# A change to a kernel

A Trainium2 kernel in raw Bass. Each change is traced through the code before it is run; then its result is given, and at the end why.

## The inputs

From the reference program:

~~~python
D_MODEL = 1024
BATCH = 1
SEQ = 128
DEPTH = 1
DEC_BATCH = 1
DEC_SEQ = 1024
PAST_LEN = 128
GRID_W = 64
D_MIX = D_MODEL
D_HY = D_MIX // 2
D_ML = D_MIX - D_HY
ML_HEADS = 4
ML_HD = D_ML // ML_HEADS
CHUNK = 128
HY_BANDS = 16
HY_EMB = 2 * HY_BANDS + 1
HY_FFN = 64
HY_DECAY_TARGET = 1e-2
HY_FAST_DECAY_PCT = 0.3
HY_SLOW_DECAY_PCT = 1.5
HY_MIN_DECAY = math.log(HY_DECAY_TARGET) / HY_SLOW_DECAY_PCT
HY_MAX_DECAY = math.log(HY_DECAY_TARGET) / HY_FAST_DECAY_PCT
D_FF = 2816
N_GATES = 4 * ML_HEADS
N_IN = 3 * D_HY + 4 * D_ML + N_GATES
N_MOD = 6 * D_MODEL
EPS = 1e-6
F32 = jnp.float32
kernel_name = 'hyena_mlstm_prefix_diffusion_step'
~~~

The reference program's inputs, by name, type and shape:

~~~text
x_prompt: float32 [1, 128, 1024]
x_sample: float32 [1, 1024, 1024]
state_mlstm_C: float32 [1, 1, 2, 4, 128, 128]
state_mlstm_n: float32 [1, 1, 2, 4, 128]
state_mlstm_m: float32 [1, 1, 2, 4]
c: float32 [1, 1024]
c_ctx: float32 [1024]
ada_w: float32 [1, 1024, 6144]
ada_b: float32 [1, 6144]
norm_mix_w: float32 [1, 1024]
w_in: float32 [1, 1024, 3600]
b_gate: float32 [1, 16]
hy_conv_w: float32 [1, 3, 1536]
hy_conv_b: float32 [1, 1536]
hy_filt_w1: float32 [1, 33, 64]
hy_filt_b1: float32 [1, 64]
hy_filt_w2: float32 [1, 64, 64]
hy_filt_b2: float32 [1, 64]
hy_filt_w3: float32 [1, 64, 64]
hy_filt_b3: float32 [1, 64]
hy_filt_w4: float32 [1, 64, 1024]
hy_freq: float32 [1, 64]
hy_bias: float32 [1, 512]
ml_conv_w: float32 [1, 3, 1024]
ml_conv_b: float32 [1, 1024]
ml_norm_w: float32 [1, 512]
w_out: float32 [1, 1024, 1024]
norm_ffn_w: float32 [1, 1024]
ffn_w_up: float32 [1, 1024, 5632]
ffn_conv_w: float32 [1, 3, 3, 5632]
ffn_conv_b: float32 [1, 5632]
ffn_w_down: float32 [1, 2816, 1024]
final_norm_w: float32 [1024]
~~~

## The kernel

This version passes the check below. Parts that the changes do not touch are left out, as marked.

~~~python
import math
from contextlib import ExitStack
import numpy as np
import concourse.bass as bass
from concourse import mybir
F32 = mybir.dt.float32
F32R = mybir.dt.float32r
ALU = mybir.AluOpType
ACT = mybir.ActivationFunctionType
P = 128
D = 1024
KD = D // P
LS, LP = 1024, 128
T = LS + LP
NB, BW = 3, 384
assert NB * BW == T
DH = 512
CH = DH // P
HEADS, HD = 4, 128
DFF = 2816
JF = DFF // P
QOFF, KOFF, VOFF, OOFF, GOFF = 3 * DH, 4 * DH, 5 * DH, 6 * DH, 7 * DH
W_IN_UNITS = [DH, DH + 256, 2 * DH, 2 * DH + 256, 0, 256] + [QOFF + 256 * i for i in range(8)]
EPS = 1e-6
UNIT = 2048
NT = T // P
ROWS = 64
PK = HEADS * NT
# ... lines 29 to 47 left out
def positions(L):
# ... lines 49 to 53 left out
    deltas = np.abs(lin(dmin, dmax, DH))
    decay = np.exp((-t * deltas[None, :]).astype(np.float64)).astype(np.float32)
    return z, decay
def constants():
    zs, ds = positions(LS)
    zp, dp = positions(LP)
    zT = np.zeros((P, DH + LP))
    zT[0:33] = np.concatenate([zs[0:DH], zp], 0).T
    zT[64:97, 0:DH] = zs[DH:].T
# ... lines 63 to 70 left out
    for kt in range(2):
        rows = slice(P * kt, P * kt + P)
        for a in range(2):
            for r in range(4):
                for b in range(2):
                    fwd_units[kt, :, a, r, b, :] = turn[a][r][rows, P * b:P * b + P].T
# ... lines 77 to 81 left out
    prompt = np.stack([c.T, sn.T, c * (2.0 / 256), sn * (2.0 / 256)], 1).reshape(P, 4 * P)
# ... lines 83 to 111 left out
    def load(self, sp, u, src, view=None):
# ... lines 113 to 131 left out
def load_forward(sp, ring, io, u, at=0):
# ... lines 133 to 138 left out
def load_w_out(sp, ring, io, u, at=0):
    ring.load(sp, at + u, io["w_out"][0, :, 256 * u:256 * u + 256].rearrange("(k p) c -> p k c", p=P), lambda r: cols(r, 256))
def weigh_rows(nc, mem, raw, done):
    for h in range(HEADS):
# ... lines 143 to 225 left out
WT = T + GAP
# ... lines 227 to 236 left out
def project_and_hyena(nc, io, mem, dram, x, h_hi, h_lo, stage, first_memory, last_out):
# ... lines 238 to 241 left out
    with Phase(nc, "hyf") as mid:
        vs = mid.sb("v_spectrum", [P, 8, DH // 2])
        cross = mid.sb("cross", [P, 8, DH // 2])
        ks = mid.sb("k_spectrum", [P, 8, DH // 2])
        v_hi = mid.sb("v_hi", [P, NT, DH], F32R)
        v_lo = mid.sb("v_lo", [P, NT, DH], F32R)
        c_hi = mid.sb("c_hi", [P, UNIT // 2], F32R)
        c_lo = mid.sb("c_lo", [P, UNIT // 2], F32R)
    with Phase(nc, "hyi") as late:
        i_hi = late.sb("i_hi", [P, 2, UNIT], F32R)
        i_lo = late.sb("i_lo", [P, 2, UNIT], F32R)
        y_hi = late.sb("y_hi", [P, 2 * DH], F32R)
        y_lo = late.sb("y_lo", [P, 2 * DH], F32R)
        y_raw = late.sb("y_raw", [P, 2 * DH])
        even = late.sb("even", [P, CH, DH])
        conv_p = late.sb("conv_p", [P, DH])
        value = late.sb("value", [P, T])
        x0 = late.sb("x0", [P, 2, T])
# ... lines 260 to 262 left out
    with Phase(nc, "proj") as ph:
# ... lines 264 to 328 left out
        rows_out = ph.sem("scan_rows_out")
# ... lines 330 to 333 left out
        ends, after, starts = chunks[:, 0:2, :], chunks[:, 2, :], chunks[:, 3, :]
        start, end, wc, m0 = (small[:, i:i + 1] for i in range(4))
        DIRS = (slice(0, PK), slice(64, 64 + PK))
        ROWS_OF = (slice(0, HEADS), slice(32, 32 + HEADS))
        def in_time(a, d):
            return a if d == 0 else a[:, ::-1]
        def packed(row):
            return row.rearrange("h (c t) -> (h c) t", t=P)
# ... lines 342 to 436 left out
        def by_two(a):
            return a[:].rearrange("p a c -> p (a c)").rearrange("p (t c) -> p t c", c=DH)
        blk = ph.block()
        @blk.sync
        def _(sp):
# ... lines 442 to 446 left out
            def store(n):
# ... lines 448 to 450 left out
                if k == "tokens":
# ... lines 452 to 456 left out
                    sp.dma_start(dram[name][3 * b:3 * b + 3, :, off:off + 256].rearrange("t p c -> p t c"),
# ... lines 458 to 467 left out
                dst = dram[k][b % CH]
                sp.dma_start(dst[:, 0:LS], src[:, 0:LS]).then_inc(sem, 16)
                sp.dma_start(dst[:, LS:T], src[:, PROMPT]).then_inc(sem, 16)
            def load_spectrum(kt):
                if kt < 0:
                    sp.wait_ge(gated, CH)
                    sp.dma_start(by_two(ks)[:, 0:2], dram["kt_prompt"]).then_inc(k_in, 16)
                else:
                    sp.wait_ge(folded, kt + 1)
                    sp.dma_start(ks[:], dram["kt"][kt]).then_inc(k_in, 16)
            def store_spectrum(kt):
                sp.wait_ge(folded, kt + 2)
                if kt < 0:
                    sp.dma_start(dram["yp"], by_two(vs)[:, 0:2]).then_inc(spectrum_out, 16)
                else:
                    sp.dma_start(dram["ys"][kt], tiles(kt)[0][:]).then_inc(spectrum_out, 16)
# ... lines 484 to 492 left out
            def load_y(g):
                if g == 0:
                    sp.wait_ge(sums_done, 9)
                    sp.wait_ge(spectrum_out, 16)
                    sp.dma_start(y_raw[:].rearrange("p (t c) -> p t c", c=DH), dram["yp"]).then_inc(y_in, 16)
                    return
                sp.wait_ge(spectrum_out, 16 * 5)
                sp.wait_ge(y_lo_done, g)
                p, c = (g - 1) // CH, (g - 1) % CH
                dst = y_raw[:].rearrange("p (k a c) -> p k a c", k=2, a=4)
                for kt in range(2):
                    src = dram["ys"][2 * kt + c // 2]
                    sp.dma_start(dst[:, kt], src[:, 4 * p:4 * p + 4, (c % 2) * P:(c % 2 + 1) * P]).then_inc(y_in, 16)
            def load_block(c):
                if c:
                    sp.wait_ge(finished, c)
                if c >= 2:
                    sp.wait_ge(y_out, 16 * (c - 1))
                for n in (hv_items[c], x0_items[c]):
                    s = count(n, *STORED) - 1
                    sp.wait_ge(stored[s % ST], 32 * (s // ST + 1))
                sp.dma_start(value[:], dram["hv"][c]).then_inc(v_in, 16)
                sp.dma_start(x0[:, c % 2, :], dram["x0"][c]).then_inc(v_in, 16)
            def store_block(c):
                if c >= CH:
                    return
                sp.wait_ge(finished, c + 1)
                sp.dma_start(dram["y"][c], x0[:, c % 2, :]).then_inc(y_out, 16)
            def gate_transfers(n):
                if n == 3:
                    sp.wait_ge(evac, count(2, "gates", "tokens"))
                    for i in range(2):
                        for d in range(2):
                            p0 = 64 * i + 32 * d
                            sp.dma_start(dram["gate_rows"][i, d], mem["gates"][p0:p0 + HEADS, :]).then_inc(gates_out, 16)
                if n == 22:
                    sp.wait_ge(gates_out, 64)
                    sp.wait_ge(rows_clear, 3)
                    for i, dst in enumerate((gi, gf)):
                        for d in range(2):
                            sp.dma_start(dst[DIRS[d], :], packed(dram["gate_rows"][i, d])).then_inc(gates_in, 16)
                    for d in range(2):
                        sp.dma_start(m0[ROWS_OF[d], :], io["state_mlstm_m"][0, 0, d].rearrange("(h o) -> h o", o=1)).then_inc(m0_in, 16)
                if n == 26:
                    sp.wait_ge(gate_max, 1)
                    for d in range(2):
                        last = (P - 1) * (1 - d)
                        for i, src in enumerate((g_max, g_b)):
                            sp.dma_start(dram["chunk_ends"][i, d].rearrange("(p o) -> p o", o=1), src[DIRS[d], last:last + 1])\
                              .then_inc(ends_out, 16)
                    sp.wait_ge(ends_out, 64)
                    for d in range(2):
                        for i in range(2):
                            sp.dma_start(ends[ROWS_OF[d], i, :], dram["chunk_ends"][i, d].rearrange("(h c) -> h c", c=NT))\
                              .then_inc(ends_in, 16)
                if n == 28:
                    sp.wait_ge(starts_made, 1)
                    for d in range(2):
                        sp.dma_start(dram["chunk_starts"][d].rearrange("(h c) -> h c", c=NT), starts[ROWS_OF[d], :])\
                          .then_inc(starts_out, 16)
                    sp.wait_ge(starts_out, 32)
                    for d in range(2):
                        sp.dma_start(start[DIRS[d], :], dram["chunk_starts"][d].rearrange("(p o) -> p o", o=1)).then_inc(starts_in, 16)
                if n == 31:
# ... lines 557 to 563 stand in the diff
                sp.wait_ge(c_lo_done, max(1, h - 1))
                half = slice(UNIT // 2 * ((h - 1) % 2), UNIT // 2 * ((h - 1) % 2) + UNIT // 2)
                sp.dma_start(constant_raw(h), io["k_fwd"][(h - 1) // 4][:, half]).then_inc(c_in[constant_kind(h)], 16)
            for n in range(len(items)):
                u = items[n][2]
                if n in (13, 15):
                    load_constants(5 if n == 13 else 6)
                if n == first_item(u):
                    if u + 2 < len(units):
                        weights_ready(sp, u + 1)
                        c0 = units[u + 2]
                        sp.dma_start(cols(raw(u + 2), 256), io["w_in"][0, :, c0:c0 + 256].rearrange("(k p) c -> p k c", p=P))\
                          .then_inc(loaded, 16)
                if n == 4:
                    sp.dma_start(constant_raw(0), io["k_prompt"]).then_inc(c_in[0], 16)
                if n == 9:
                    load_spectrum(-1)
                if n == 10:
                    load_constants(1)
                    load_constants(2)
                if n in (11, 19):
                    store_spectrum((n - 13) // 2)
                if n == 11:
                    load_spectrum(0)
                if n == 19:
                    load_inverse(0)
                    load_y(0)
                if n in (21, 22):
                    load_inverse(n - 20)
                if 21 <= n <= 28:
                    load_y(n - 20)
                if n == 27:
                    weights_ready(sp, 13)
                    sp.wait_ge(i_lo_done, 3)
                    for i in range(2):
                        sp.dma_start(cols(mem["w_raw"][:, i, :], 256), io["w_out"][0, :, 256 * i:256 * i + 256]
                                     .rearrange("(k p) c -> p k c", p=P)).then_inc(w_out_in, 16)
                if n > 26:
                    store_block(n - 27)
                if 26 <= n < 30:
                    load_block(n - 26)
                gate_transfers(n)
                if kind(n) in STORED:
                    store(n)
                if n in (13, 15, 17):
                    kt = (n - 13) // 2
                    store_spectrum(kt)
                    load_spectrum(kt + 1)
            sp.wait_ge(rows_out, 16 * 6)
            sp.wait_ge(w_out_in, 32)
            sp.wait_ge(y_out, 16 * CH)
            total = count(len(items) - 1, *STORED) - ST
            for i in range(ST):
                sp.wait_ge(stored[i], 32 * ((total - i + ST - 1) // ST))
        @blk.gpsimd
        def _(pool):
            nc.gpsimd.memset(gw[:], 0.0).then_inc(gw_zero, 1)
            nc.gpsimd.memset(gb[:], 0.0).then_inc(gw_zero, 1)
            def split_unit_lo(u):
                pool.wait_ge(w_hi_done, u)
                dst = mem["w_lo"][:, split_at(u), :]
                nc.gpsimd.tensor_tensor(dst, raw(u), mem["w_hi"][:, split_at(u), :].bitcast(F32), ALU.subtract)\
                  .then_inc(w_lo_done, 1)
            for n in range(CHUNKS):
                if lo_splitter(n) == "pool":
                    split_chunk_lo(nc.gpsimd, n)
                if n == 18:
                    split_unit_lo(1)
            pool.wait_ge(gw_hi, 1)
            nc.gpsimd.tensor_tensor(gl[:], gw[:], gh[:].bitcast(F32), ALU.subtract).then_inc(gw_lo, 1)
            def split_constants_lo(h):
                pool.wait_ge(c_hi_done, h + 1)
                n = constant_width(h)
                nc.gpsimd.tensor_tensor(c_lo[:, 0:n], constant_raw(h), c_hi[:, 0:n].bitcast(F32), ALU.subtract).then_inc(c_lo_done, 1)
            def constants_between(n, i):
                what, r = part_at(n, i)
                if what == "prompt":
                    split_constants_lo(1)
                if what == "sums" and r < 7:
                    split_constants_lo(r + 2)
            for n in range(len(items)):
                u = items[n][2]
                if n == 10:
                    split_constants_lo(0)
                constants_between(n, 0)
                if n == 21:
                    pool.wait_ge(sums_done, 9)
                    for a in (gi, gf, small):
                        nc.gpsimd.memset(a[:], 0.0).then_inc(rows_clear, 1)
                if kind(n) == "k":
                    pool.wait_ge(silued, count(n, "q", "k"))
                    nc.gpsimd.tensor_scalar(stage_of(n), stage_of(n), HD ** -0.5, 0.0, ALU.mult, ALU.add).then_inc(scaled, 1)
                if n == last_item(u) and u + 2 < len(units):
                    split_unit_lo(u + 2)
                constants_between(n, 2)
            pool.wait_ge(w_out_hi, 1)
            nc.gpsimd.tensor_tensor(mem["w_lo"][:, 1, :], mem["w_raw"][:, 1, :], mem["w_hi"][:, 1, :].bitcast(F32), ALU.subtract)
        @blk.tensor
        def _(pe):
            def norm_chunk(n):
                g, k = n // KD, n % KD
                if n >= 2:
                    pe.wait_ge(full_done, n - 1)
                for i, t in enumerate(GROUPS[g]):
                    last = nc.tensor.transpose(ps[:, 6 + n % 2, i * P:(i + 1) * P], x[:, t, k * P:(k + 1) * P], mem["ident"][:])
                last.then_inc(turned, 1)
            def block_pieces(n, w_hi, w_lo, pieces, chunks):
                out = product_at(n)
                return product(nc, [out[:, a:z] for a, z in pieces], w_hi, w_lo, lambda k, i: h_hi[:, k, pieces[i][0]:pieces[i][1]],
                               lambda k, i: h_lo[:, k, pieces[i][0]:pieces[i][1]], chunks,
                               first=chunks[0] == 0, last=chunks[-1] == KD - 1)
            def weights(n):
# ... lines 676 to 704 left out
            def sums(h):
# ... lines 706 to 718 left out
                on = slice(half * (DH // 2), (half + 1) * (DH // 2))
                for i in range(2):
                    for q in range(2):
                        r = residue(sine, i, q)
                        last = product(nc, [ps[:, 6 + i, q * (DH // 2):(q + 1) * (DH // 2)]], lambda t: ch[:, 2 * r + t, :],
# ... lines 724 to 726 left out
            def transform_back(g):
# ... lines 728 to 736 left out
                if g == 0:
                    yh, yl = (a[:].rearrange("p (t c) -> p t c", c=DH) for a in (y_hi, y_lo))
# ... lines 739 to 792 left out
        def _(act):
# ... lines 794 to 881 left out
            for n in range(len(items)):
# ... lines 883 to 894 left out
                if k == "gates":
                    out = product_at(n)
                    nc.scalar.activation(mem["gates"][:, 0:LS], out[:, 0:LS], ACT.Identity, bias=gb[:, 0:1])
                    nc.scalar.activation(mem["gates"][:, LS:T], out[:, PROMPT], ACT.Identity, bias=gb[:, 0:1]).then_inc(evac, 1)
# ... lines 899 to 922 left out
        def _(dve):
# ... lines 924 to 997 left out
            def finish(c):
# ... lines 999 to 1006 left out
                step.do(stt(out=value[:, LS:T], in0=conv_p[:, c * P:(c + 1) * P], scalar=gain_p, in1=value[:, LS:T],
# ... lines 1008 to 1044 left out
            def gate_parts(n):
# ... lines 1046 to 1051 left out
                if n == 25:
# ... lines 1053 to 1058 left out
                    for d, on in enumerate(DIRS):
# ... lines 1060 to 1062 left out
                    for d, on in enumerate(DIRS):
# ... lines 1064 to 1080 left out
                if n == 29:
# ... lines 1082 to 1085 left out
                    for d, on in enumerate(DIRS):
# ... lines 1087 to 1122 left out
FW = DH + LP
def modulation_and_taps(nc, io, mem, k_hi, k_lo):
# ... lines 1125 to 1128 left out
    with Phase(nc, "filt") as ph:
# ... lines 1130 to 1134 left out
        w4 = ph.sb("w4", [P, 2 * DH])
        w4_pm = ph.sb("w4_pm", [P, 2, DH])
# ... lines 1137 to 1141 left out
        summed = ph.sb("summed", [P, 2, 2, DH])
        largest = ph.sb("largest", [P, DH])
        decay = ph.sb("decay", [P, 2, DH])
        size = ph.sb("size", [P, 2, 2, DH])
        arg, turns = (size[:].rearrange("p a b c -> p (a b c)")[:, i * FW:(i + 1) * FW] for i in range(2))
        absum = ph.sb("absum", [P, 2, DH])
# ... lines 1148 to 1151 left out
        rows_in = ph.sem("rows_in")
# ... lines 1153 to 1206 left out
        def positions_of(j):
            if j == NT - 1:
                return 0, slice(DH, FW)
# ... lines 1210 to 1215 left out
        def _(sp):
# ... lines 1217 to 1228 left out
            for p in range(PARTS):
# ... lines 1230 to 1236 left out
                if p == 2:
                    sp.wait_ge(zeroed, 1)
                    for dst, src in loads:
                        sp.dma_start(dst, src).then_inc(rows_in, 16)
# ... lines 1241 to 1243 left out
        def _(pool):
# ... lines 1245 to 1248 left out
            a, b = w4[:, 0:DH], w4[:, DH:2 * DH]
# ... lines 1250 to 1263 left out
        def _(pe):
# ... lines 1265 to 1301 left out
            for layer in range(1, 3):
                mlp_layer(layer)
                if layer == 2:
                    pe.wait_ge(rows_in, 16 * n_rows)
# ... lines 1306 to 1462 left out
def filter_spectra(nc, io, mem, dram, x_hi, x_lo, norm, stage):
    STEPS4 = [(kt, half) for kt in range(2) for half in range(2)]
    HC2 = DH // 2
    with Phase(nc, "kt") as ph:
# ... lines 1467 to 1479 left out
        prompt = stage[:, 0, 0:2 * DH].rearrange("p (a c) -> p a c", a=2)
# ... lines 1481 to 1487 left out
        def _(sp):
# ... lines 1489 to 1494 left out
            sp.dma_start(dram["kt_prompt"], prompt).then_inc(prompt_out, 16)
            for n in range(4):
                sp.wait_ge(spec_done, n + 1)
                sp.dma_start(dram["kt"][n], spec[:, n % 2]).then_inc(spec_out[n % 2], 16)
# ... lines 1499 to 1538 left out
            ring.split_hi(act, 2)
            for g in range(12):
                n = g // 3
                act.wait_ge(full, g + 2)
                if n and g % 3 == 0:
                    act.wait_ge(spec_done, n)
                if n and g % 3 == 2:
                    act.wait_ge(read, g - 2)
                nc.scalar.activation(low_part(g).rearrange("p a c -> p (a c)"), pair(g)[:, 1, :], ACT.Copy).then_inc(odd, 1)
                if g == 7:
                    ring.split_hi(act, 3)
                if g % 3 == 2:
                    if n >= 2:
                        norm.take_root(act, n - 2)
                    if n >= 1:
                        norm.squares(act, n - 1)
            norm.take_root(act, 2)
        @blk.vector
        def _(dve):
            step = Chain(dve, step_sem)
            tt = nc.vector.tensor_tensor
            dve.wait_ge(full, 1)
            nc.vector.tensor_copy(prompt, pair(2)).then_inc(prompt_read, 1)
            for g in range(12):
                n = g // 3
                bank, low = pair(g)[:, 0, :].rearrange("p (a c) -> p a c", c=HC2), low_part(g)
                dve.wait_ge(odd, g + 1)
                if g % 3 < 2:
                    m = g % 3
                    step.do(tt(parts[:, 4 * m:4 * m + 2, :], bank, low, ALU.add))
                    tt(low[:, m, :], bank[:, m, :], low[:, m, :], ALU.subtract).then_inc(read, 1)
                    continue
                tt(parts[:, 3:7:3, :], bank, low, ALU.subtract).then_inc(read, 1)
                dve.wait_ge(read, g + 1)
                if n >= 2:
                    dve.wait_ge(spec_out[n % 2], 16)
                butterflies(step, tt, spec[:, n % 2], parts)
                dve.sem_inc(spec_done, 1)
                if n >= 2:
                    norm.scale(dve, n - 2)
                if n >= 1:
                    norm.mean(dve, n - 1)
            norm.scale(dve, 2)
G_SRC, G_FLOOR, G_STATE = range(3)
def chunk_units():
    units = [(0, 8, 0, True), (1, 8, 0, True)]
    for j in range(8):
        units += [(0, j, 1, j < 7), (1, 7 - j, 1, j < 7)]
    return units
def phase_mixer(nc, io, mem, dram, x, mean_sq, last_out):
    with Phase(nc, "mlstm") as outer:
        hacc = outer.sb("h", [P, NT, HEADS, HD])
        C = outer.sb("C", [P, 2, 8, HD + 1])
        sum_sq = outer.sb("sum_sq", [P, NT, HEADS])
        parts_in = {c: outer.sem(f"output_parts_in{c}") for c in range(NT)}
        chunk_scan(nc, io, mem, dram, x, hacc, C, sum_sq, parts_in, last_out)
        mixer_output(nc, io, mem, dram, x, hacc, C, sum_sq, parts_in, mean_sq)
def chunk_scan(nc, io, mem, dram, x, hacc, C, sum_sq, parts_in, last_out):
    ps = mem["psum"]
    units = chunk_units()
    N = len(units)
# ... lines 1600 to 1606 stand in the diff
            order.append(un[1])
    first_unit = {c: min(n for n, un in enumerate(units) if un[1] == c) for c in order}
    second_unit = {c: max(n for n, un in enumerate(units) if un[1] == c) for c in order}
    def is_first(n):
        return first_unit[units[n][1]] == n
    def updates_before(n):
        return sum(1 for i in ups if i < n)
    def updates_upto_same(n):
        d, c, s, _ = units[n]
        last = [i for i in ups if i < n and units[i][0] == d and units[i][2] == s]
        return updates_before(last[-1]) + 1 if last else 0
    with Phase(nc, "scan") as ph:
        mask = ph.sb("mask", [P, 2, P])
        col = ph.sb("col", [P, 3, P])
        wcb = ph.sb("wcb", [P, P])
        q, k = x[:, 0:HC, :], x[:, HC:KD, :]
        kn = ph.sb("k_tok", [P, NT, HC, HD])
        v = ph.sb("v", [P, NT, HC, HD + 1])
        c_rows = ph.sb("c_rows", [P, 8, HD])
        n_rows = ph.sb("n_rows", [8, HD])
        spread = ph.sb("rows_spread", [P, RB, 2, HC, P])
        top = ph.sb("top", [P, 2, HC, P])
        dec = ph.sb("decay", [P, 2, HC, P])
        prob = ph.sb("prob", [P, 2, HC, P])
        qw = ph.sb("weighted_q", [P, 2, HC, P])
        wv = ph.sb("weighted_v", [P, 2, HC, E])
        den = ph.sb("den", [P, 2, HC])
        first_exp = ph.sb("first_exp", [P, 1])
        square = ph.sb("square", [P, HC, HD])
        squared = ph.sem("squared")
        w_out_hi = ph.sem("w_out_hi")
        mask_in = ph.sem("mask_in")
        chunk_in = [ph.sem(f"keys_and_queries_in{c}") for c in range(NT)]
        v_in = [ph.sem(f"values_in{c}") for c in range(NT)]
        c_in = ph.sem("state_in")
        cleared = ph.sem("state_cleared")
        ones_set = ph.sem("ones_set")
        col_turned = ph.sem("gate_columns_transposed")
        col_done = ph.sem("gate_columns_copied")
        k_turned = ph.sem("keys_transposed")
        k_copied = ph.sem("keys_copied")
        c_turned = ph.sem("state_transposed")
        c_copied = ph.sem("state_copied")
        rows_in = [ph.sem(f"rows_in{i}") for i in range(RB)]
        score = ph.sem("scores_done")
        top_done = ph.sem("top_done")
        dec_done = ph.sem("decay_done")
        prob_done = ph.sem("prob_done")
        qw_done = ph.sem("weighted_q_done")
        wv_done = ph.sem("weighted_v_done")
        num_done = ph.sem("numerators_done")
        den_done = ph.sem("denominators_done")
        state_mm = ph.sem("state_product_done")
        state_done = ph.sem("state_updated")
        set_done = ph.sem("h_set")
        add_done = ph.sem("h_added")
        step_sem = ph.sem("dve_step")
        B_S, B_N, B_C = 0, 2, 6
        blk = ph.block()
        def heads(bank):
            return ps[:, bank, :].rearrange("p (h d) -> p h d", h=HC)
        def wide(bank, h):
            return ps[:, bank + h // 2, (h % 2) * E:(h % 2) * E + E]
        def at_heads(a, d, c):
            return a[:, 64 * d + c:64 * d + c + 3 * NT + 1:NT]
        def wait_out(eng, n):
            if is_first(n):
                eng.wait_ge(set_done, sum(is_first(i) for i in range(n + 1)))
            else:
                eng.wait_ge(add_done, sum(not is_first(i) for i in range(n + 1)))
        def keys_before(n):
            return sum(1 for c in order if first_unit[c] <= n)
        @blk.sync
        def _(sp):
            def load_chunk(c):
                tok = slice(c * P, (c + 1) * P)
                sp.dma_start(k[:, :, tok], dram["k"][:, :, tok].rearrange("h p t -> p h t")).then_inc(chunk_in[c], 16)
                sp.dma_start(q[:, :, tok], dram["q"][:, :, tok].rearrange("h p t -> p h t")).then_inc(chunk_in[c], 16)
                sp.dma_start(v[:, c, :, 0:HD], dram["v"][c].rearrange("p (h d) -> p h d", h=HEADS)).then_inc(v_in[c], 16)
            def load_rows(n):
                d, c, s, up = units[n]
# ... lines 1688 to 1696 stand in the diff
            load_rows(1)
            sp.dma_start(c_rows[:], io["state_mlstm_C"][0, 0].rearrange("d h e k -> e (d h) k")).then_inc(c_in, 16)
            sp.dma_start(n_rows[:], io["state_mlstm_n"][0, 0].rearrange("d h k -> (d h) k")).then_inc(c_in, 16)
            load_chunk(order[1])
            load_rows(2)
            load_chunk(order[2])
            def load_parts(c):
                tok = slice(c * P, (c + 1) * P)
                sp.wait_ge(score, second_unit[c] + 1)
                sp.wait_ge(qw_done, second_unit[c] + 1)
                sp.dma_start(q[:, :, tok], dram["y"][0:CH, :, tok].rearrange("k p t -> p k t")).then_inc(parts_in[c], 16)
                sp.dma_start(k[:, :, tok], dram["o"][c].rearrange("p (h d) -> p h d", h=HC)).then_inc(parts_in[c], 16)
            sp.wait_ge(last_out, 64)
            for n in range(3, N + 3):
                if n < len(order):
                    load_chunk(order[n])
                if n < N:
                    load_rows(n)
                for c in order:
                    if second_unit[c] == n - 3:
                        load_parts(c)
        @blk.tensor
        def _(pe):
            def scores(n):
                d, c, s, up = units[n]
                tok = slice(c * P, (c + 1) * P)
                pe.wait_ge(chunk_in[c], 32)
                if n >= 2:
                    pe.wait_ge(prob_done, n - 1)
                if n >= 1:
                    pe.wait_ge(k_copied, keys_before(n - 1))
                for h in range(HC):
                    ins = nc.tensor.matmul(heads(B_S + n % 2)[:, h, :], k[:, h, tok], q[:, h, tok], start=True, stop=True)
                ins.then_inc(score, 1)
            def turn_keys(c, bank):
                pe.wait_ge(chunk_in[c], 32)
                for h in range(HC):
                    ins = nc.tensor.transpose(heads(bank)[:, h, :], k[:, h, c * P:(c + 1) * P], mem["ident"][:])
                ins.then_inc(k_turned, 1)
            for i, src in enumerate((0, 1, 2)):
                nc.tensor.transpose(ps[:, 2, i * P:(i + 1) * P], mem["gates"][:, src * P:(src + 1) * P], mem["ident"][:])
            nc.tensor.matmul(ps[:, 2, 3 * P:4 * P], mem["ones"][:], mem["gates"][:, 3 * P:4 * P], start=True, stop=True)\
              .then_inc(col_turned, 1)
            def turn_state():
                pe.wait_ge(c_in, 32)
                for i in range(8):
                    nc.tensor.transpose(ps[:, B_C + i // 4, (i % 4) * P:(i % 4 + 1) * P], c_rows[:, i, :], mem["ident"][:])
                nc.tensor.transpose(ps[:, 5, 0:8], n_rows[:], mem["ident"][0:8, 0:8]).then_inc(c_turned, 1)
            scores(0)
            turn_keys(order[0], 1)
            for n in range(N):
                d, c, s, up = units[n]
                num = B_N + 2 * (n % 2)
                if n + 1 < N:
                    scores(n + 1)
                pe.wait_ge(prob_done, n + 1)
                if n + 1 < N and n >= 1 and is_first(n + 1):
                    turn_keys(units[n + 1][1], B_S + n % 2)
                if n == 0:
                    pe.wait_ge(col_done, 1)
                    pe.wait_ge(ones_set, 1)
                    pe.wait_ge(cleared, 1)
                if n >= 2:
                    wait_out(pe, n - 2)
                pe.wait_ge(qw_done, n + 1)
                if updates_upto_same(n):
                    pe.wait_ge(state_done, updates_upto_same(n))
                pe.wait_ge(v_in[c], 16)
                for h in range(HC):
                    nc.tensor.matmul(wide(num, h), prob[:, n % 2, h, :], v[:, c, h, :], start=True, stop=False)
                    ins = nc.tensor.matmul(wide(num, h), qw[:, n % 2, h, :], C[:, s, 4 * d + h, :], start=False, stop=True)
                ins.then_inc(num_done, 1)
                if n == 0:
                    turn_state()
                    pe.wait_ge(c_copied, 3)
                if up:
                    j = updates_before(n)
                    pe.wait_ge(wv_done, j + 1)
                    pe.wait_ge(k_copied, keys_before(n))
                    if j >= 1:
                        pe.wait_ge(state_done, j)
                    for h in range(HC):
                        ins = nc.tensor.matmul(wide(B_C, h), kn[:, c, h, :], wv[:, j % 2, h, :], start=True, stop=True)
                    ins.then_inc(state_mm, 1)
        @blk.gpsimd
# ... lines 1782 to 1788 stand in the diff
                                        mask[:, d, :].unsqueeze(1).broadcast_to([P, HC, P]), ALU.add).then_inc(top_done, 1)
            nc.gpsimd.memset(v[:, :, :, HD:HD + 1], 1.0).then_inc(ones_set, 1)
            nc.gpsimd.memset(C[:, 0], 0.0).then_inc(cleared, 1)
            pool.wait_ge(mask_in, 16)
            masked(0)
            masked(1)
            pool.wait_ge(col_done, 1)
            for n in range(N):
                d, c, s, up = units[n]
                if n + 1 < N and n >= 1:
                    masked(n + 1)
                if n >= 2:
                    pool.wait_ge(num_done, n - 1)
                pool.wait_ge(chunk_in[c], 32)
                nc.gpsimd.tensor_tensor(qw[:, n % 2], q[:, :, c * P:(c + 1) * P], spread[:, n % RB, 1], ALU.mult)\
                  .then_inc(qw_done, 1)
                if up:
                    j = updates_before(n)
                    if j >= 2:
                        pool.wait_ge(state_mm, j - 1)
                    if n == 0:
                        pool.wait_ge(ones_set, 1)
                    pool.wait_ge(v_in[c], 16)
                    w = at_heads(col[:, G_STATE, :], d, c).unsqueeze(2).broadcast_to([P, HC, E])
                    nc.gpsimd.tensor_tensor(wv[:, j % 2], v[:, c], w, ALU.mult).then_inc(wv_done, 1)
            pool.wait_ge(w_out_hi, 1)
            nc.gpsimd.tensor_tensor(mem["w_lo"][:, 0, :], mem["w_raw"][:, 0, :], mem["w_hi"][:, 0, :].bitcast(F32), ALU.subtract)
        @blk.scalar
        def _(act):
            def copy_keys(i):
                act.wait_ge(k_turned, i + 1)
                c = order[i]
                bank = 1 if i == 0 else B_S + (first_unit[c] - 1) % 2
                nc.scalar.activation(kn[:, c], heads(bank), ACT.Copy).then_inc(k_copied, 1)
            def squares(n):
                c = units[n][1]
                if second_unit[c] == n:
                    wait_out(act, n)
                    for h in range(HC):
                        nc.scalar.activation(square[:, h, :], hacc[:, c, h, :], ACT.Square, accum_out=sum_sq[:, c, h:h + 1])\
                          .then_inc(squared, 1)
                    act.wait_ge(squared, HC * (1 + sum(1 for m in second_unit.values() if m < n)))
            def decays(n):
                act.wait_ge(top_done, n + 1)
                if n >= 2:
                    act.wait_ge(prob_done, n - 1)
                d, c, s, up = units[n]
                for h in range(HC):
                    r = 64 * d + NT * h + c
                    ins = nc.scalar.activation(dec[:, n % 2, h, :], top[:, n % 2, h, :], ACT.Exp, scale=-1.0,
                                               bias=col[:, G_SRC, r:r + 1])
                ins.then_inc(dec_done, 1)
            def set_h(n):
                act.wait_ge(den_done, n + 1)
                num = B_N + 2 * (n % 2)
                for h in range(HC):
                    ins = nc.scalar.activation(hacc[:, units[n][1], h, :], wide(num, h)[:, 0:HD], ACT.Copy,
                                               scale=den[:, n % 2, h:h + 1])
                ins.then_inc(set_done, 1)
            nc.scalar.activation(first_exp[:], mem["ones"][:, 0:1], ACT.Exp)
# ... lines 1849 to 1869 left out
        def _(dve):
# ... lines 1871 to 1884 left out
            for n in range(N):
# ... lines 1886 to 1891 left out
                if up:
                    j, r0 = updates_before(n), 4 * d
                    dve.wait_ge(state_mm, j + 1)
                    for h in range(HC):
# ... lines 1896 to 1913 left out
                for h in range(HC):
# ... lines 1915 to 1918 left out
def mixer_output(nc, io, mem, dram, x, hacc, C, ss, parts_in, mean_sq):
    ps = mem["psum"]
    HC = HEADS
# ... lines 1922 to 1924 left out
    y_raw, o = x[:, 0:HC, :], x[:, HC:KD, :]
    with Phase(nc, "mixer") as ph:
        full = ph.sem("product_done")
        ring = WeightRing(nc, ph, mem, lambda u: (full, 2 * (u + 1)), ahead=2)
        y_hi = ph.sb("y_hi", [P, KD, T], F32R)
        y_lo = ph.sb("y_lo", [P, KD, T], F32R)
        sum_sq = ph.sb("sum_sq", [P, T])
        square = ph.sb("square", [P, T])
# ... lines 1933 to 1983 left out
        def _(pe):
            def turn_chunk(t):
# ... lines 1986 to 1988 left out
                for h in range(HC):
# ... lines 1990 to 2012 left out
            for i in range(2):
                for h in range(HC):
# ... lines 2015 to 2048 left out
        def _(act):
            def hyena_hi(k):
                nc.scalar.activation(y_hi[:, k, :], y_raw[:, k, :], ACT.Copy).then_inc(hy_hi, 1)
            def mlstm_hi(t):
                act.wait_ge(turned, t + 1)
                nc.scalar.activation(y_hi[:, HC:KD, chunk_at(t)], ps[:, 6 + t % 2, :].rearrange("p (h t) -> p h t", t=P), ACT.Copy)\
# ... lines 2055 to 2110 left out
        def _(dve):
# ... lines 2112 to 2116 left out
            def gate(t):
                c = order[t]
                dve.wait_ge(parts_in[c], 32)
                for h in range(HC):
# ... lines 2121 to 2123 left out
            def mlstm_lo(t):
                dve.wait_ge(ml_hi, t + 1)
                tt(y_lo[:, HC:KD, chunk_at(t)], ps[:, 6 + t % 2, :].rearrange("p (h t) -> p h t", t=P),
                   y_hi[:, HC:KD, chunk_at(t)].bitcast(F32), ALU.subtract).then_inc(ml_lo, 1)
# ... lines 2128 to 2171 left out
def add_gated(nc, ps_slot, x, gate):
# ... lines 2173 to 2176 left out
    return stt(out=x[:, LS:T], in0=ps_slot[:, 2, 256:BW], scalar=gate[:, 1:2], in1=x[:, LS:T], op0=ALU.mult, op1=ALU.add)
def feed_forward(nc, io, mem, x, token_mean, h_hi, h_lo):
# ... lines 2179 to 2182 left out
    PIECES = ((0, 320), (320, 832), (832, T))
# ... lines 2184 to 2186 left out
    with Phase(nc, "mlp") as ph:
        acc_a = ph.sb("acc_a", [P, 2, T])
        acc_v = mem["w_raw"][:, 1, 0:T]
        g_hi = ph.sb("g_hi", [P, 4, T], F32R)
        g_lo = ph.sb("g_lo", [P, 4, T], F32R)
# ... lines 2192 to 2305 left out
        def product_at(n):
            a = 3 * 512 * (n % 2) + LEAD
            return flat[:, a:a + T]
# ... lines 2309 to 2323 left out
        def _(sp):
# ... lines 2325 to 2327 left out
            sp.dma_start(norm_w, io["final_norm_w"].rearrange("(o c) -> o c", o=1).broadcast_to([P, D])).then_inc(norm_w_in, 16)
# ... lines 2329 to 2433 left out
        def _(dve):
            stt = nc.vector.scalar_tensor_tensor
            steps = [0]
            def tap(i, loc, acc, t, before):
# ... lines 2438 to 2454 left out
                if dy == 0:
                    out = acc[:, LS + c0:T - max(0, dx)]
                    if dx > 0:
                        dve.wait_ge(tap_done, done - 1)
                    stt(out=out, in0=up_at[:, LS + c0 + dx:T - max(0, dx) + dx], scalar=weight(i, loc, t), in1=out,
# ... lines 2460 to 2554 left out
        def _(pe):
# ... lines 2556 to 2571 left out
            def spread(p):
# ... lines 2573 to 2579 left out
                                           start=True, stop=True)
                ins.then_inc(spread_done, 1)
            def down_third(m, wh, wl, gh, gl, c, chunks):
                _, b = down_place(m)
                if m >= 2:
                    pe.wait_ge(added, m - 1)
                product(nc, [ps[:, 6 + m % 2, 0:BW]], lambda k: wh[:, k, c:c + P], lambda k: wl[:, k, c:c + P],
                        lambda k, _: gh[:, k, b * BW:(b + 1) * BW], lambda k, _: gl[:, k, b * BW:(b + 1) * BW],
                        chunks).then_inc(down_done, 1)
            def pair_downs(pair):
                pe.wait_ge(g_lo_done, 4 * pair + 4)
                for half in range(2):
                    u = unit("d", pair, half)
                    ready(u)
                    wh, wl = cols(w_hi[:, u % 2, :], 512), cols(w_lo[:, u % 2, :], 512)
                    for n in range(THIRDS // 2):
                        down_third(THIRDS * pair + THIRDS // 2 * half + n, wh, wl, g_hi, g_lo, P * (n // 3), range(4))
            spread(0)
            spread(1)
            for n in range(CHUNKS):
                wait_h_lo(pe, n)
                for loc in range(2):
                    up_product(0, loc, PIECES[n // KD:n // KD + 1], [n % KD])
                if n == KD - 1:
                    spread(2)
            for i in range(STEPS):
                if i:
                    up_product(i, 0)
                    up_product(i, 1)
                if has_downs(i):
                    pair_downs(i // 2 - 1)
                up_product(i, 2)
                up_product(i, 3)
            pair_downs(PAIRS - 1)
            u = unit("e", 0)
            ready(u)
            pe.wait_ge(g_lo_done, 2 * STEPS)
            wh, wl = cols(w_hi[:, u % 2, :], D), cols(w_lo[:, u % 2, :], D)
            for n in range(THIRDS):
                down_third(FIRST + n, wh, wl, h_hi, h_lo, P * (n % KD), range(2))
                for t in range(NT):
                    if tile_after(t) == FIRST + n:
                        pe.wait_ge(added, FIRST + KD * (t // 3 + 1))
                        if t >= 3:
                            pe.wait_ge(scaled, t - 2)
                        for k in range(KD):
                            last = nc.tensor.transpose(tile_banks(t)[:, k // 4, (k % 4) * P:(k % 4 + 1) * P],
                                                       x[:, k, t * P:(t + 1) * P], mem["ident"][:])
                        last.then_inc(turned, 1)
OUTS = [("y_prompt", (1, LP, D)), ("y_sample", (1, LS, D)), ("new_C", (1, 1, 2, HEADS, HD, HD)),
        ("new_n", (1, 1, 2, HEADS, HD)), ("new_m", (1, 1, 2, HEADS))]
def build(nc, io):
    with ExitStack() as ctx:
        def sb(name, shape, dt=F32):
            return ctx.enter_context(nc.sbuf_tensor(name, shape, dt))
        mem = {"psum": ctx.enter_context(nc.psum_tensor("psum", [P, 8, 512], F32)),
               "par": sb("par", [P, NPAR]), "mod": sb("mod", [P, 48, 2]),
               "gain_mix": sb("gain_mix", [P, KD, 2]), "gain_ffn": sb("gain_ffn", [P, KD, 2]),
               "ident": sb("ident", [P, P]), "ones": sb("ones", [P, P]),
               "filter_gain": sb("filter_gain", [P, 2 * CH]),
               "w_raw": sb("w_raw", [P, 2, UNIT]), "w_hi": sb("w_hi", [P, 2, UNIT], F32R),
# ... lines 2641 to 2647 stand in the diff
            @blk.vector
            def _(dve):
                nc.vector.memset(mem["ones"][:], 1.0)
        with ExitStack() as early:
            front = early.enter_context(Phase(nc, "front"))
            last_out = front.sem("last_gates_out")
            with Phase(nc, "head") as head:
                big_hi, big_lo = (head.sb(n, [P, KD * HT], F32R) for n in ("big_hi", "big_lo"))
                k_hi, k_lo = (b[:, 0:KD * T].rearrange("p (i t c) -> p i t c", i=2, t=NT) for b in (big_hi, big_lo))
                h_hi, h_lo = (b[:].rearrange("p (k t) -> p k t", k=KD) for b in (big_hi, big_lo))
                modulation_and_taps(nc, io, mem, k_hi, k_lo)
                mem["gates"] = front.sb("gates", [P, T], side="right")
                stage = head.sb("stage", [P, 2, WT], side="right")
                with Phase(nc, "rownorm") as ph:
                    norm = RowNorm(nc, io, ph)
                    filter_spectra(nc, io, mem, dram, k_hi, k_lo, norm, stage)
                    first_memory = project_memory(nc, ph)
                project_and_hyena(nc, io, mem, dram, norm.x, h_hi, h_lo, stage, first_memory, last_out)
            with Phase(nc, "tail") as outer:
                x = outer.sb("x", [P, KD, T])
                mean_sq = outer.sb("mean_sq", [P, NT])
                phase_mixer(nc, io, mem, dram, x, mean_sq, last_out)
                early.close()
                with Phase(nc, "ffn") as mid:
                    h_hi = mid.sb("h_hi", [P, KD, T], F32R)
                    h_lo = mid.sb("h_lo", [P, KD, T], F32R)
                    feed_forward(nc, io, mem, x, mean_sq, h_hi, h_lo)
        Phase.cleared.close()
        Phase.cleared = None
def kernel(**inputs):
    import concourse.bacc as bacc
    from concourse.bass_utils import run_bass_kernel_spmd
    nc = bacc.Bacc("TRN2", target_bir_lowering=False, num_devices=1)
    arrays = {n: np.ascontiguousarray(a) for n, a in inputs.items()}
    arrays.update(constants())
    io = {n: nc.dram_tensor(n, a.shape, F32, kind="ExternalInput").ap() for n, a in arrays.items()}
    for n, shape in OUTS:
        io[n] = nc.dram_tensor(n, shape, F32, kind="ExternalOutput").ap()
    build(nc, io)
    r = run_bass_kernel_spmd(nc, [arrays], core_ids=[0])
    return tuple(np.asarray(r.results[0][n]) for n, _ in OUTS)
~~~

## The check

Each version is built for the chip and then run in the instruction-level simulator with its race detector on. The run must end, and the outputs must be finite and agree with the reference within bounds. A version can fail by a data race, a semaphore race, a deadlock, NaN or inf, wrong values, a read of memory that it has not written, or a refusal by the build. The simulator fills memory that was never written with NaN and refuses most reads of bytes that still belong to an earlier tile. The race detector takes semaphore waits and drains, with what follows from them, as order. Queue order serves between TensorE's matmuls and transposes, except in the row-tile case below; on another engine it does not order a compute instruction's write after an earlier compute instruction's read, whatever the distance. It also counts as data races, when nothing orders them, two engines on one PSUM bank and 32-partition quadrant, reads included; two matmuls from different row tiles of one tiling mode into one bank and quadrant; and two Pool instructions in which different Q7 cores both read or both write the same 16 partitions, the cores being counted from each operand's start partition. A wait on an engine's compute instruction covers its earlier compute instructions. Most reads of SBUF or PSUM bytes last written under another tensor's name are refused, padding included.

## Change 1, to the kernel above

~~~diff
--- before.py
+++ after.py
@@ -557,7 +557,8 @@
                     sp.wait_ge(gate_exp, 4)
                     for i, src in enumerate((g_top, g_inter)):
                         for d in range(2):
-                            sp.dma_start(packed(dram["scan_rows"][i, HEADS * d:HEADS * d + HEADS, :]), src[DIRS[d], :]).then_inc(rows_out, 16)
+                            sp.dma_start(dram["scan_rows"][d, :, i].rearrange("c h t -> h c t"),
+                                         src[DIRS[d], :].rearrange("(h c) t -> h c t", c=NT)).then_inc(rows_out, 16)
                     for d in range(2):
                         sp.dma_start(io["new_m"][0, 0, d].rearrange("(h o) -> h o", o=1), after[ROWS_OF[d], NT - 1:NT]).then_inc(rows_out, 16)
             def load_constants(h):
@@ -1600,7 +1601,7 @@
     ups = [n for n, un in enumerate(units) if un[3]]
     HC = HEADS
     E = HD + 1
-    RB = 3
+    RB = 4
     order = []
     for un in units:
         if un[1] not in order:
@@ -1688,9 +1689,8 @@
                 if n >= RB:
                     sp.wait_ge(top_done, n - RB + 1)
                     sp.wait_ge(qw_done, n - RB + 1)
-                for i in range(2):
-                    src = dram["scan_rows"][i:i + 1, HC * d:HC * d + HC, c * P:(c + 1) * P]
-                    sp.dma_start(spread[:, n % RB, i], src.broadcast_to([P, HC, P])).then_inc(rows_in[n % RB], 16)
+                src = dram["scan_rows"][d, c:c + 1].rearrange("o i h t -> o (i h t)").broadcast_to([P, 2 * HC * P])
+                sp.dma_start(spread[:, n % RB].rearrange("p i h t -> p (i h t)"), src).then_inc(rows_in[n % RB], 16)
             load_rows(0)
             sp.dma_start(mask[:], io["k_mask"]).then_inc(mask_in, 16)
             load_chunk(order[0])
@@ -1782,7 +1782,7 @@
         def _(pool):
             def masked(n):
                 d, c, s, up = units[n]
-                pool.wait_ge(rows_in[n % RB], 32 * (n // RB + 1))
+                pool.wait_ge(rows_in[n % RB], 16 * (n // RB + 1))
                 if n >= 2:
                     pool.wait_ge(dec_done, n - 1)
                 nc.gpsimd.tensor_tensor(top[:, n % 2], spread[:, n % RB, 0],
@@ -2641,7 +2641,7 @@
                "w_lo": sb("w_lo", [P, 2, UNIT], F32R)}
         dram = {n: nc.dram_tensor(f"scratch_{n}", shape, F32).ap() for n, shape in dict(
             x0=(CH, P, T), hv=(CH, P, T), q=(CH, P, T), k=(CH, P, T),
-            v=(NT, P, DH), o=(NT, P, DH), y=(KD, P, T), scan_rows=(2, 2 * HEADS, T),
+            v=(NT, P, DH), o=(NT, P, DH), y=(KD, P, T), scan_rows=(2, NT, 2, HEADS, P),
             kt=(4, P, 8, DH // 2), kt_prompt=(P, 2, DH), ys=(4, P, 8, DH // 2), yp=(P, 2, DH), gate_rows=(2, 2, HEADS, T), chunk_ends=(2, 2, PK), chunk_starts=(2, PK)).items()}
         with Phase(nc, "init") as ph:
             blk = ph.block()
~~~

### Trace

1. The diff, hunk by hunk.
- Hunk 1: the `n == 31` transfers on sync. Source `src[DIRS[d], :]` of `g_top` and `g_inter` is now viewed as `h c t`. Destination is `scan_rows[d, :, i]`. Semaphore `rows_out`.
- Hunk 2: `RB` goes from 3 to 4. This touches `spread` and the list `rows_in`.
- Hunk 3: two broadcast loads per unit become one, over the flattened slot of `spread`. `rows_in` now gets 16 per load.
- Hunk 4: Pool's `masked` waits for 16 per use of a slot, not 32.
- Hunk 5: `scan_rows` changes from (2, 8, 1152) to (2, 9, 2, 4, 128).

2. Element count of `scan_rows`. Before: 2 * 8 * 1152 = 18432. After: 2 * 9 * 2 * 4 * 128 = 18432. The axes are now d, chunk, i, head, time. `scan_rows[d, :, i]` leaves (9, 4, 128), and `"c h t -> h c t"` gives (4, 9, 128) with steps 128, 1024 and 1 in DRAM. The loader takes `scan_rows[d, c:c + 1]`, which is (1, 2, 4, 128), and flattens it to `o (i h t)` = (1, 1024), contiguous. The axes agree between writer and reader.

3. Does the load put each value in its place? `spread[:, n % RB]` is (128, 2, 4, 128), flattened to (128, 1024). The source broadcasts one row of 1024 to 128 partitions. Index i = 0 lands in `spread[:, slot, 0]`, which `masked` reads. Index i = 1 lands in `spread[:, slot, 1]`, which the weighted-q multiply reads. On the SBUF side the partition is dim 0 alone and the rest is contiguous. A repeated source is allowed for a DMA. This access closes.

4. Semaphore values. Units number 2 + 16 = 18, so n runs from 0 to 17. Slot of n = 0 is 0, with a wait of 16 * 1. For n = 4 the slot is 0 again and the wait is 32. For n = 9 the slot is 1 and the wait is 48. For n = 17 the slot is 1 and the wait is 80, the fifth load into slot 1 (1, 5, 9, 13, 17). The loads supply exactly 80.

5. Can two loads of one slot be in flight together? `load_rows(4)` first executes `sp.wait_ge(top_done, n - RB + 1)` with value 1 and `sp.wait_ge(qw_done, n - RB + 1)` with value 1. `top_done` = 1 follows `masked(0)`, which waited for `rows_in[0]` at 16. At n = 17 the waits are 14 and 14, so unit 13, the previous user of slot 1, is finished in both Pool reads. Only one DMA is pending per semaphore, and the overwrite follows both printed readers. No semaphore race is visible.

6. Can the deeper ring deadlock? Sync now issues load 3 with no ring wait. Load 4 needs unit 0 only, whose rows and chunk were issued before the loop. At n = 17, sync has previously issued the rows for units up to 16, while it needs only unit 13. `load_parts` for `second_unit[c] == n - 3` comes after `load_rows(n)`, so more rows are available ahead of it than unit n - 3 needs. The wait pattern closes.

7. Space. `spread` grows by 2 * 4 * 128 * 4 = 4096 bytes, to 16384. Scan tensors: 1024 + 1536 + 512 + 18432 + 18576 + 4096 + 512 + 16384 + 4 * 4096 + 4128 + 32 + 4 + 2048 = 83668. Outer tensors: 18432 + 8256 + 144 = 26832. Tail: 36864 + 36. Permanent printed ones: 49152 for the three weight tensors, 1024 for `ident` and `ones`, 384, 128 and 32 for the small ones; `gates` 4608. Together 202728 bytes against about 208 KiB. `par`, of width `NPAR`, and anything else left out have about 10,100 bytes. The total cannot be completed, and nothing printed exceeds the limit.

8. The `rows_out` count. The store loop still issues 2 * 2 = 4 transfers and the `new_m` loop issues 2. That gives 96, which matches `sp.wait_ge(rows_out, 16 * 6)` at the end of the phase on sync, before the scan's sync block issues `load_rows(0)`. The DRAM write precedes the DRAM reads.

9. The operand on the SBUF side of the new store. The old line was `src[DIRS[d], :]`, 36 partitions in dim 0 and 128 elements, with the split made by `packed(...)` on DRAM. The new source is `src[DIRS[d], :].rearrange("(h c) t -> h c t", c=NT)`. Its dims are h with a step of 9 rows and count 4, c with a step of one row and count 9, and t with step 1 and count 128. Is the middle dim an address in another partition?

10. Could h and c merge back into one dim of 36? On the SBUF side alone 9 * 1 row = the h step, so the steps would allow it. On the DRAM side h steps 128 and c steps 1024; 9 * 1024 is not 128, so the pair cannot be merged on both sides. The three-dim form has to stand.

11. The Trainium skill's page "DMA: Bandwidth & Descriptors" says that the partition of an SBUF-side pattern comes from dim 0 only. A later dim that steps whole partitions is applied inside the same partition's row; such a transfer builds and runs, but addresses unrelated bytes. Its advice is to do the blocking with separate DMAs or on the DRAM side, as the old line did. The exemption is a destination walked through a shape register; this operand is a source.

12. By hand for d = 0, i = 0, `g_top`. For h = 0, c = 0 the read is partition 0, its own row, right. For h = 0, c = 1 the intended place is partition 1, but the address is partition 0, one row further on. If the row is the 128 fp32 values that `src[DIRS[d], :]` copies, that is 512 bytes past the start, beyond the end of the tensor. For c = 8 it is 4096 bytes past. For h = 3 the partition is 27 if the step of 9 rows in dim 0 is honoured, with the same runs past the end. Of 36 rows only the 4 with c = 0 stay inside the tensor.

13. What lies in those bytes? The lines that make `g_top` and `g_inter` are left out. Whatever follows belongs to a different tensor's name or was never written, if these are tensors of their own. Under the check's rule on bytes written under another name, such a read is refused. If they were views of one larger tensor, the step would be a row of that tensor, and the read would likewise run past its end.

14. Does an earlier fault exist? The scan changes of steps 2 to 7 show none, and the store at n = 31 runs before the scan begins. The printed text does not show whether the builder objects to the partition dim, or whether the simulator resolves the pattern by flat tensor indexing; under the latter the values would be correct.

15. Weighing. The ring depth, halved counts and DRAM layout agree. The one fault is the source view of step 9, met on every schedule at its first transfer. By the addressing rule it reads past the row into bytes outside the tensor. The forecast is a refused read, ahead of wrong values or a build refusal.

Verdict before the run: it reads memory that it has not written, or goes out of bounds (chance of passing: 35 in 100).

### Result

The version was refused by the build.

~~~text
AssertionError: Cannot rearrange SBTensorHandle or PSumTensorHandle across different partitions
  line 2665, in build: project_and_hyena(nc, io, mem, dram, norm.x, h_hi, h_lo, stage, first_memory, last_out)
  line 440, in project_and_hyena: @blk.sync
  line 606, in _: gate_transfers(n)
  line 561, in gate_transfers: src[DIRS[d], :].rearrange("(h c) t -> h c t", c=NT)).then_inc(rows_out, 16)
~~~

## Trying a fix

Steps 9 to 11 found the operand: line 561 splits the 36 partitions of `src[DIRS[d], :]` into `h c`, and the build refuses that view. Separate head stores of 9 partitions keep the new DRAM layout; `rows_out` must then count 16 + 2 = 18 transfers.

~~~diff
--- before.py
+++ after.py
@@ -558,6 +558,7 @@
                     for i, src in enumerate((g_top, g_inter)):
                         for d in range(2):
-                            sp.dma_start(dram["scan_rows"][d, :, i].rearrange("c h t -> h c t"),
-                                         src[DIRS[d], :].rearrange("(h c) t -> h c t", c=NT)).then_inc(rows_out, 16)
+                            for h in range(HEADS):
+                                r = 64 * d + NT * h
+                                sp.dma_start(dram["scan_rows"][d, :, i, h], src[r:r + NT, :]).then_inc(rows_out, 16)
                     for d in range(2):
                         sp.dma_start(io["new_m"][0, 0, d].rearrange("(h o) -> h o", o=1), after[ROWS_OF[d], NT - 1:NT]).then_inc(rows_out, 16)
@@ -611,5 +612,5 @@
                     store_spectrum(kt)
                     load_spectrum(kt + 1)
-            sp.wait_ge(rows_out, 16 * 6)
+            sp.wait_ge(rows_out, 16 * 18)
             sp.wait_ge(w_out_in, 32)
             sp.wait_ge(y_out, 16 * CH)
~~~

Each store now pairs `[9, 128]` on both sides, with rows `64 * d + NT * h` onward in the order that `DIRS` packs. The end wait of 288 equals 2 * 2 * 4 + 2 transfers of 16. The scan's own rearranges touch free dims or DRAM only. Remaining risks are the 4096 extra bytes of `spread`, whose total cannot be completed from the print, and a left-out wait on `rows_out`. A pass is likely. Chance of passing: 83 in 100.

The patched version passed the check.

The pass confirms that the per-head stores build and that 18 transfers satisfy the wait; the patched version was not run on a chip. It cures the fault: the split of partitions is gone, while the ring of four, the single load per unit and the new `scan_rows` layout stay. It gives up the four wide stores for sixteen of 9 partitions. The two hunks ran together, so neither is proven alone.

## Why change 1 failed

The deciding rule comes from the message: the builder refuses a rearrange of an SBUF or PSUM tensor across partitions, here a split of its partition dim, and it does so when the view is made, before this transfer is formed. The Trainium skill's DMA page gives a likely ground for it, the addressing rule cited in the trace. Before the change the on-chip side kept the whole slice in dim 0, and `packed(...)` reshaped only the DRAM operand.

On a chip. The build refuses this version, so no program exists and nothing reaches a chip.

The trace in hindsight. Step 11 took "builds and runs" as covering this form, and steps 12, 13 and 15 followed the transfer to a refused read, which became the verdict. Step 14 said the printed text does not show whether the builder objects, and step 15 named a build refusal only behind the refused read, without an argument for that order. The quoted warning concerns patterns that reach the DMA, while this line asks a builder method to split the partition dim of an on-chip tensor. The printed code hinted at the difference: the `h c` splits of `dram["chunk_ends"]` and `dram["chunk_starts"]` are on DRAM operands, and the printed rearranges of on-chip tensors leave `p` alone, as in `by_two`. That is a hint, not proof of a refusal.

Step 12's addresses were never reached. The `rows_out` count of step 8 held for the change as written; the patched version needs a new one. It keeps the counts of `rows_in` and the layout of `scan_rows`, and its pass bears them out in the check. The pass also settles the total that step 7 left open: the larger `spread` fits.

To carry over. When a DMA is re-laid out in raw Bass, check each `rearrange` of an on-chip tensor for a regrouping across partitions, such as a split of its partition dim: this builder refuses it at the call, so regroup on the DRAM side, or use one transfer per partition block and recount the waits.
